# A change to a kernel

A Trainium2 kernel in raw Bass. Each change is traced through the code before it is run; then its result is given, and at the end why.

## The inputs

From the reference program:

~~~python
D_MODEL = 1024
BATCH = 1
SEQ = 512
DEPTH = 1
N_MEM = 256
MIX_WIDTH = D_MODEL
DA_WIDTH = MIX_WIDTH // 2
CV_WIDTH = MIX_WIDTH - DA_WIDTH
DA_HEADS = 4
DA_VDIM = DA_WIDTH // DA_HEADS
DA_QKDIM = DA_VDIM // 2
ROT_DIM = DA_QKDIM // 4
ROPE_THETA = 500000.0
Q_BLOCK = 128
CV_KERNEL = 31
X_HEADS = 4
X_HEAD_DIM = D_MODEL // X_HEADS
D_FF = 2816
FFN_KERNEL = 3
EPS = 1e-6
Q_COLS = DA_HEADS * 2 * DA_QKDIM
K_COLS = DA_HEADS * 2 * DA_QKDIM
V_COLS = DA_HEADS * DA_VDIM
CV_COLS = 2 * CV_WIDTH
IN_COLS = Q_COLS + K_COLS + V_COLS + CV_COLS
SB_HEADS = 8
SB_HEAD_DIM = 128
SB_WIDTH = SB_HEADS * SB_HEAD_DIM
SB_BLOCK = 128
GDN_HEADS = 8
GDN_HEAD_DIM = 128
GDN_WIDTH = GDN_HEADS * GDN_HEAD_DIM
GDN_CONV = 4
GDN_CHUNK = 64
PEER_HEADS = 8
PEER_N_KEYS = 128
PEER_N_EXPERTS = PEER_N_KEYS * PEER_N_KEYS
PEER_D_KEY = 256
PEER_HALF = PEER_D_KEY // 2
PEER_TOPK = 16
PEER_TOKEN_BLOCK = 128
IN_WIDTH = 3 * SB_WIDTH + 3 * GDN_WIDTH + GDN_WIDTH + 2 * GDN_HEADS + 2 * D_MODEL
def setup_inputs(seed=0):
    out = dict(first_inputs(seed))
    for name, value in second_inputs(seed + 1).items():
        if name != "x":
            out[name + "_2"] = value
    return out
def setup_inputs(seed=0):
    import zlib
    import numpy as np
    out = dict(_drawn_inputs(seed))
    spreads = {}
    factors = {'subln_g': 3.09,
     'cv_ln_g': 3.518,
     'cv_ln_b': 3.933,
     'norm_cross_g': 8.0,
     'norm_mem_g': 7.666,
     'norm_ffn_g': 2.794,
     'mix_norm_w_2': 2.962,
     'sb_q_norm_w_2': 25.807,
     'sb_k_norm_w_2': 25.842,
     'gdn_out_norm_w_2': 15.914,
     'ffn_norm_w_2': 26.24}
    for name, (base, spread) in spreads.items():
        noise = np.random.default_rng([zlib.crc32(name.encode()), seed]).standard_normal(out[name].shape)
        drawn = base * np.exp(spread * noise) if base else spread * noise
        out[name] = __import__('jax').numpy.asarray(drawn.astype(out[name].dtype))
    for name, factor in factors.items():
        out[name] = (out[name] * factor).astype(out[name].dtype)
    return out
~~~

## The kernel

This version passes the check below. Parts that the changes do not touch are left out, as marked.

~~~python
import math
from contextlib import ExitStack
import numpy as np
import concourse.bass as bass
from concourse import mybir
P = 128
F32 = mybir.dt.float32
F32R = mybir.dt.float32r
U32 = mybir.dt.uint32
I32 = mybir.dt.int32
ALU = mybir.AluOpType
ACT = mybir.ActivationFunctionType
AX = mybir.AxisListType.X
D = 1024
S = 512
KB = D // P
TB = S // P
# ... lines 18 to 22 left out
NH2 = 8
GROUPS = 16
EARLY = 12
# ... lines 26 to 45 left out
TILE = {}
# ... lines 47 to 50 left out
    TILE[_name] = _at
    _at += _n
N_TILES = _at
RAWS, HIS, LOS = 3, 3, 2
BANK, BEFORE_IN_BANK = [], []
# ... lines 56 to 62 stand in the diff
    r = np.arange(P)
    def put(name, a):
# ... lines 65 to 94 left out
        self.eng, self.sem, self.n = eng, sem, 0
# ... lines 96 to 99 left out
class Side:
    def __init__(self, eng, sems, barrier_name, others):
        self.eng, self.sems = eng, sems
        self.n = {}
        self.phase, self.me, self.others = 0, barrier_name, others
    def wait(self, name, k=1):
        self.n[name] = self.n.get(name, 0) + k
        self.eng.wait_ge(self.sems(name), self.n[name])
    def at(self, name, value):
        if value > 0:
            self.eng.wait_ge(self.sems(name), value)
    def made(self, name):
        k = self.n.get("made " + name, 0)
        self.n["made " + name] = k + 1
        return k
    def prime(self, name, k=1):
        self.eng.drain().then_inc(self.sems(name), k)
    def arrive(self):
        self.phase += 1
        self.eng.drain().then_inc(self.sems(self.me), 1)
    def meet(self):
        self.arrive()
        for o in self.others:
            self.eng.wait_ge(self.sems(o), self.phase)
def build(nc, a, first=True, second=True):
    with ExitStack() as ctx:
        sem_of = {}
        def sems(name):
            if name not in sem_of:
                sem_of[name] = ctx.enter_context(nc.semaphore(name))
            return sem_of[name]
        def sb(name, shape, dt=F32, on=None):
            return (on or ctx).enter_context(nc.sbuf_tensor("sb_" + name, shape, dt))
        ps = [ctx.enter_context(nc.psum_tensor(f"bank{i}", [P, 512], F32)) for i in range(8)]
        cst = sb("consts", [P, N_CONST])
        par = sb("params", [P, N_PARAM])
        xT = sb("xT", [P, KB, S])
# ... lines 137 to 141 left out
        sq = sb("sq", [P, 4, S])
        tmp = sb("tmp", [P, 4, S])
        dg = sb("dg", [P, 2, S])
        st = sb("st", [P, 5, 64])
        def C(name, i=0, n=None):
            o, w = CONSTS[name]
            return cst[:, o + i:o + i + (n or w)]
        def PM(name, i=0, n=1):
# ... lines 150 to 155 stand in the diff
                for more in inner:
                    got.update(more())
            return got
        B = {}
        B.update(over([("kmem", [P, 8, NMEM], F32), ("vmem", [P, MB, D], F32)], (
            lambda: over([("memT", [P, 8, NMEM], F32), ("mH", [P, 8, NMEM], F32R), ("mL", [P, 8, NMEM], F32R),
                          ("vmT", [P, 4, NMEM], F32)]),
            lambda: over([("qkT", [P, 8, S], F32), ("vT", [P, 4, S], F32), ("vtok", [P, TB, S], F32),
                          ("cpad", [P, 4, S + 32], F32), ("cacc", [P, 4, S], F32), ("cos", [P, S], F32),
                          ("sin", [P, S], F32), ("pos", [P, S], I32), ("p", [P, 2, 2, S], F32),
                          ("att", [P, 2, S], F32), ("attT", [P, 2, S], F32), ("oT", [P, 4, S], F32)]),
# ... lines 167 to 176 stand in the diff
                        ("state", [P, 8, P], F32), ("ga", [P, 10, TB, 8], F32)]),)),
                lambda: over([("goH", [P, 8, S], F32R), ("goL", [P, 8, S], F32R), ("gg", [P, 8, S], F32)]))))))
        B.update(over([("slots", [P, 3, S], F32)], (
            lambda: over([("qp", [P, 16, S], F32), ("keys", [P, 16, P], F32), ("work", [P, 256], F32),
# ... lines 181 to 188 left out
        gates, acts = a["gates"], a["acts"]
        block = ctx.enter_context(nc.Block())
        W = a["weights"]
        ident, ones = C("ident"), C("ones")
        def tile_ready(E, t):
            E.eng.wait_ge(sems("tile_done"), t + 1)
        def emptied(E, t):
            E.eng.wait_ge(sems(f"bank_free{BANK[t]}"), BEFORE_IN_BANK[t] + 1)
        def empties(ins, t):
# ... lines 198 to 207 stand in the diff
                for k in range(nk):
                    if when:
                        when(k)
                    square(E, src(g, k), w)
# ... lines 212 to 216 left out
        def root_act(E, m):
            E.wait("var_ready")
            nc.scalar.activation(st[:, 1, 0:m], st[:, 0, 0:m], ACT.Sqrt).then_inc(sems("std_ready"), 1)
        def sum_block(E, first, g=0, nt=TB):
            if first:
                E.at("var_ready", E.made("norm"))
            E.wait("sq_ready")
            i = E.made("sq")
            for t in range(nt):
                o = g * nt + t
                mm = nc.tensor.matmul(ps[2][:, o:o + 1], sq[:, i % 4, t * P:(t + 1) * P], ones[:, 0:1],
                                      start=(first and t == 0), stop=True, skip_group_check=True)
            mm.then_inc(sems("sq_used"), 1)
        def norm_pe(E, groups, nk, src, nt=TB, summed=False, **_):
# ... lines 231 to 236 left out
        def spread_pe(E, w=S):
# ... lines 238 to 241 left out
                             start=True, stop=True).then_inc(sems("rb_ready"), 1)
        def norm_dve(E, chain, groups, nk, src, gain, scale, nt=TB, split=None, dst=None, each="lo_ready"):
# ... lines 244 to 251 left out
        def root_dve(E, chain, groups, nk, scale, nt=TB):
# ... lines 253 to 255 left out
            v.tensor_scalar(st[:, 0, 0:m], ps[2][:, 0:m], scale, EPS, ALU.mult, ALU.add).then_inc(sems("var_ready"), 1)
# ... lines 257 to 262 left out
        def diagonal(E, g, nt=TB):
# ... lines 264 to 269 left out
        def spread_out(E, g, nk, src, gain, w, split, dst, each, held):
            v = nc.vector
            E.wait("rb_ready")
            r = ps[3 + E.made("rbr") % 2][:, 0:w]
            for k in range(nk):
# ... lines 275 to 289 left out
                else:
                    ins.then_inc(sems("rb_used" if k == nk - 1 else each), 1)
# ... lines 292 to 311 stand in the diff
        def hi_part(E, H, w=S):
            E.wait("v_ready")
            i = E.made("v")
            nc.scalar.activation(H, tmp[:, i % 4, 0:w], ACT.Copy).then_inc(sems("hi_ready"), 1)
        def lo_part(E, what, w=S, name="lo_ready"):
            i, (H, L) = what
            E.wait("hi_ready")
            nc.vector.tensor_tensor(L, tmp[:, i % 4, 0:w], H.bitcast(F32), ALU.subtract).then_inc(sems(name), 1)
# ... lines 320 to 326 left out
        NORMS = {
            "mem": dict(groups=1, nk=KB, nt=MB, src=lambda g, k: B["memT"][:, k, :],
                        gain=lambda g, k: PM("norm_mem", k), scale=1.0 / D,
# ... lines 330 to 334 left out
            "heads": dict(groups=4, nk=1, src=lambda g, k: B["oT"][:, g, :], gain=lambda g, k: sc[:, 4:5],
                          scale=1.0 / P, split=lambda g, k: (hH[:, g, :], hL[:, g, :])),
            "ln": dict(groups=1, nk=4, src=lambda g, k: B["cacc"][:, k, :], gain=lambda g, k: PM("ln_g", k),
                       scale=1.0 / 512, dst=lambda g, k: B["cacc"][:, k, :]),
# ... lines 339 to 364 left out
        def second_pe(E, products, products_and_sums, parts_ready, one_tile, turn, h_hi, h_lo):
            pe = E.eng
# ... lines 367 to 375 stand in the diff
                    after(7)
            def turn_values(b):
                emptied(E, TILE["sb_qkv"] + 16 + b)
                E.at("sbv_turned", b - 1)
                for t in range(TB):
                    mm = turn(ps[5 + b % 2][:, t * P:(t + 1) * P], B["sbv"][:, b, t * P:(t + 1) * P])
                mm.then_inc(sems("sbv_turn"), 1)
            tiles_beside_norm("sb_qkv", 8)
# ... lines 384 to 390 stand in the diff
                mm = nc.tensor.matmul(sb_in(4, kb), B["sbk"][:, h, kb * P:(kb + 1) * P],
                                      B["sbq"][:, h, kb * P:S], start=True, stop=True)
                if kb < TB - 1:
                    mm.then_inc(sems("sb_z"), 1)
            def sb_sums(h, kb):
# ... lines 396 to 399 left out
                for later in range(kb + 1, TB):
                    mm = nc.tensor.matmul(sb_in(0, kb)[:, P * (later - kb):], ones,
                                          B["Lp"][:, offs[later]:offs[later] + qw[later]],
# ... lines 403 to 410 stand in the diff
                        sb_scores(h + 1, kb)
# ... lines 412 to 429 stand in the diff
            for t in range(TB):
                mm = turn(ps[5][:, t * P:(t + 1) * P], tmp[:, 0, t * P:(t + 1) * P])
            mm.then_inc(sems("ba_turned"), 1)
            products("gdn_qkv", 8, h_hi, h_lo)
            E.wait("g_ready")
            pe.matmul(ps[6][:, 0:32], C("upi"), B["ga"][:, 1], start=True, stop=True)
            pe.matmul(ps[6][:, 32:64], ones, B["ga"][:, 1], start=True, stop=True).then_inc(sems("g_sums"), 1)
# ... lines 437 to 439 left out
            for tb in range(TB):
                ts = slice(tb * P, (tb + 1) * P)
                E.at("gd_end", 2 * tb)
                for c in range(2):
# ... lines 444 to 450 left out
                    for y in range(2):
                        E.wait("gd_diag")
                        pe.matmul(ps[4 + y][:, :], ones, dg[:, y, :], start=True, stop=True).then_inc(sems("gd_rows"), 1)
                    for x in range(4):
                        pe.matmul(ps[2][:, col(x)], B["gk"][:, 4 * c + x, ts], B["gk"][:, 4 * c + x, ts], start=True, stop=True)
# ... lines 456 to 467 stand in the diff
                        for x in range(4):
                            mm = pe.matmul(ps[X_BANK[c]][:, col(x)], g["N"][:, x], g["T"][:, x] if lv else ident,
                                           start=True, stop=True)
                        mm.then_inc(sems("gd_X"), 1)
                    for c in range(2 if lv else 0):
                        g = G[c]
                        E.wait("gd_Xc")
                        if lv < LEVELS - 1:
                            for x in range(4):
                                mm = pe.matmul(ps[Y_BANK[c]][:, col(x)], g["R"][:, x], g["X"][:, x], start=True, stop=True)
                            mm.then_inc(sems("gd_Y"), 1)
# ... lines 479 to 484 stand in the diff
                    mm.then_inc(sems("gd_kS"), 1)
# ... lines 486 to 491 left out
                for c in range(2):
# ... lines 493 to 498 left out
                    for x in range(4):
# ... lines 500 to 509 stand in the diff
            E.arrive()
            products("wq", 16, h_hi, h_lo, ready=parts_ready)
            E.meet()
            t0 = TILE["peer"]
            pe.wait_ge(sems("keys_in"), 16)
            def key_scores(u):
                tb, h = u // 8, u % 8
# ... lines 517 to 551 left out
            def v_tile(t, z, group):
                one_tile(t, lambda k: B["pzH"][:, z, k, :], lambda k: B["pzL"][:, z, k, :],
                         ready=None if group is None else lambda k: E.at("pz_ready", 8 * group + k + 1))
# ... lines 555 to 566 left out
        def second_act(E, eng, copy_tiles, squares_behind):
            if not first:
                eng.wait_ge(sems("x_in"), 16)
            def normed(k):
                if first and k < KB - 1:
                    E.wait("x_normed")
                elif first:
# ... lines 574 to 579 stand in the diff
                emptied(E, TILE["sb_qkv"] + at - 1)
# ... lines 581 to 589 stand in the diff
                    E.at("sb_a", TB * (h - 1))
# ... lines 591 to 594 left out
                    act.activation(t_all, t_all, ACT.Exp, scale=-1.0).then_inc(sems("sb_step"), 1)
                    E.wait("sb_step")
# ... lines 597 to 614 stand in the diff
            copy_tiles("ba", 1, lambda b: tmp[:, 0, :])
            ga = lambda n: B["ga"][:, n]
            E.wait("ba_raw")
            act.activation(ga(0), ga(8), ACT.Sigmoid).then_inc(sems("ga_act"), 1)
            act.activation(ga(2), ga(9), ACT.Abs).then_inc(sems("ga_step"), 1)
            E.wait("ga_step")
            act.activation(ga(2), ga(2), ACT.Exp, scale=-1.0).then_inc(sems("ga_step"), 1)
# ... lines 622 to 624 left out
            for i in range(24):
                if i == 9:
                    E.wait("gc_ready")
# ... lines 628 to 642 stand in the diff
                for c in range(2):
                    g = G[c]
                    E.eng.wait_ge(sems("gd_rows"), 2 * (2 * tb + c) + 1)
                    E.at("gd_end", 2 * tb)
# ... lines 647 to 652 stand in the diff
                        act.activation(G[c]["X"], bank4(X_BANK[c]), ACT.Copy).then_inc(sems("gd_Xc"), 1)
                for c in range(2):
# ... lines 655 to 670 stand in the diff
            E.meet()
            squares_behind("out2")
            norm_act(E, squared=True, **NORMS["ffn2"])
# ... lines 674 to 678 left out
            def early_gelu(n):
# ... lines 680 to 682 left out
                act.activation(sq[:, slot, :], bank(t), ACT.Gelu).then_inc(sems(f"bank_free{BANK[t]}"), 1)
                emptied(E, t)
                eng.dma_start(acts[n], sq[:, slot, :]).then_inc(sems(f"spilled{slot}"), 16)
            def keep_slots(tb):
                for c in range(3):
                    E.wait("slots_turned")
                    act.activation(B["slots"][:, c, tb * P:(tb + 1) * P], ps[4 + c][:, 0:P], ACT.Copy).then_inc(sems("slots_copied"), 1)
# ... lines 690 to 745 left out
            for i in range(EARLY):
                for e in range(8):
                    E.eng.wait_ge(sems("pz_v"), 8 * (LATE + i) + e + 1)
                    act.activation(B["pzH"][:, (i + 1) % 2, e, :], tmp[:, e % 4, :], ACT.Copy).then_inc(sems("pz_hi"), 1)
# ... lines 750 to 752 left out
        def second_dve(E, eng, chain, add_tiles):
            chain(v.tensor_scalar(sc[:, 5:6], PM("sbq"), P ** -0.5, None, ALU.mult))
# ... lines 755 to 760 left out
            for b in range(9):
                if b < 8:
                    norm_beside_dve(E, chain, b, **NORMS["sb_k"])
                if b:
                    E.wait("sbv_turn")
# ... lines 766 to 771 stand in the diff
                    for m, o, i in parts:
                        z, t_z = ps[4 + m][:, i], sb_t[h % 2][:, o]
                        E.at("sb_S", 3 * h)
                        chain(v.scalar_tensor_tensor(out=B["Lp"][:, o], in0=z, scalar=0.0, in1=t_z, op0=ALU.max, op1=ALU.add))
                        v.scalar_tensor_tensor(out=t_z, in0=z, scalar=0.0, in1=t_z, op0=ALU.min, op1=ALU.subtract).then_inc(sems("sb_ls"), 1)
                        if m == 2:
                            d = slice(offs[3], offs[3] + P)
# ... lines 779 to 784 stand in the diff
                        E.wait("sb_a")
                        w_d = sb_a[(h - 1) % 2][:, d]
                        v.tensor_tensor(w_d, w_d, C("ups"), ALU.mult).then_inc(sems("sb_am"), 1)
                if h < NH2:
                    for n, (m, o, i) in enumerate(parts):
                        l_a = sb_t[h % 2][:, o]
# ... lines 791 to 801 stand in the diff
                E.wait("sb_gate")
                empties(v.tensor_tensor(B["merged"][:, b, :], B["merged"][:, b, :], bank(t), ALU.mult), t)
# ... lines 804 to 808 left out
            v.tensor_tensor(ga(9), bt[:, :, 8:16], PM("dt", 0, 8).unsqueeze(1).to_broadcast([P, TB, 8]), ALU.add).then_inc(sems("ba_raw"), 1)
# ... lines 810 to 814 left out
            for i in range(24):
                if i == 8:
# ... lines 817 to 820 left out
                    v.tensor_tensor(ga(5), ga(4), ga(2), ALU.subtract).then_inc(sems("gc_ready"), 1)
# ... lines 822 to 839 left out
            bank4 = lambda m: ps[m][:, :].rearrange("p (x t) -> p x t", x=4)
            d4 = lambda m: dg[:, m, :].rearrange("p (x t) -> p x t", x=4)
            wide = lambda ap: ap.unsqueeze(1).to_broadcast(bc)
            for tb in range(TB):
                ts = slice(tb * P, (tb + 1) * P)
                gs = lambda m, c: B["ga"][:, m, tb, 4 * c:4 * c + 4].unsqueeze(2).to_broadcast(bc)
                def next_level(c, lv):
                    g = G[c]
                    v.tensor_tensor(g["N"], g["LT"], wide(C("levels", lv * P, P)), ALU.mult).then_inc(sems("gd_N"), 1)
                for c in range(2):
# ... lines 850 to 852 left out
                    v.tensor_tensor(d4(0), wide(C("upi")), gs(1, c), ALU.mult).then_inc(sems("gd_diag"), 1)
                    v.tensor_tensor(d4(1), wide(ident), gs(0, c), ALU.mult).then_inc(sems("gd_diag"), 1)
                    E.wait("gd_er")
# ... lines 856 to 869 stand in the diff
                    E.wait("gd_setup")
                    next_level(c, 0)
                for lv in range(LEVELS):
                    for c in range(2):
                        g = G[c]
                        E.eng.wait_ge(sems("gd_X"), 14 * tb + 2 * lv + c + 1)
                        if lv == 0:
                            v.tensor_tensor(g["T"], wide(ident), bank4(X_BANK[c]), ALU.subtract).then_inc(sems("gd_T"), 1)
                            v.tensor_tensor(g["R"], wide(ident), g["N"], ALU.subtract).then_inc(sems("gd_R"), 1)
# ... lines 879 to 881 left out
                    for c in range(2 if lv else 0):
                        g = G[c]
                        if lv < LEVELS - 1:
                            E.wait("gd_Y")
                            v.tensor_tensor(g["T"], g["T"], bank4(Y_BANK[c]), ALU.subtract).then_inc(sems("gd_T"), 1)
                        E.wait("gd_YT")
                        v.tensor_tensor(g["R"], g["R"], bank4(X_BANK[c]), ALU.subtract).then_inc(sems("gd_R"), 1)
                for c in range(2):
# ... lines 890 to 892 left out
                    v.tensor_tensor(g["N"], g["N"], g["vb"], ALU.add).then_inc(sems("gd_rhs"), 1)
                for c in range(2):
                    h = slice(4 * c, 4 * c + 4)
                    E.wait("gd_o")
                    chain(v.tensor_copy(B["gq"][:, h, ts], bank4(4 + c)))
# ... lines 898 to 900 left out
                    v.tensor_tensor(st8, st8, bank4(6 + c), ALU.add).then_inc(sems("gd_end"), 1)
            E.meet()
            def gated_lo(g):
# ... lines 904 to 917 stand in the diff
                E.wait("hi_ready")
                v.tensor_tensor(hL[:, b, :], B["merged"][:, b, :], hH[:, b, :].bitcast(F32), ALU.subtract).then_inc(sems("merged_parts"), 1)
            for b in range(8):
# ... lines 921 to 923 left out
                empties(v.tensor_tensor(tmp[:, b % 4, :], bank(t), B["gg"][:, b, :], ALU.mult), t)
                emptied(E, t)
                v.tensor_tensor(B["merged"][:, b, :], B["merged"][:, b, :], tmp[:, b % 4, :], ALU.add).then_inc(sems("merged"), 1)
                if b:
# ... lines 928 to 933 stand in the diff
            E.meet()
            u8 = lambda o: slice(8 * o, 8 * o + 8)
            for u in range(32):
                tb, h = u // 8, u % 8
# ... lines 938 to 1039 left out
        def _(sp):
# ... lines 1041 to 1044 left out
            sp.dma_start(xT[:], a["xT"].rearrange("(k p) t -> p k t", p=P)).then_inc(sems("x_in"), 16)
# ... lines 1046 to 1050 left out
        def _(pool):
            for t in range(N_TILES):
                pool.wait_ge(sems(f"raw_in{t % RAWS}"), 16 * (t // RAWS) + 16)
                if t >= HIS:
                    pool.wait_ge(sems("tile_done"), t - HIS + 1)
# ... lines 1056 to 1059 left out
                    pool.wait_ge(sems("tile_done"), t - LOS + 1)
                nc.gpsimd.tensor_tensor(wL[:, t % LOS, :], raw[:, t % RAWS, :], wH[:, t % HIS, :].bitcast(F32),
                                        ALU.subtract).then_inc(sems("weights_lo"), 1)
        @block.tensor
        def _(pe):
# ... lines 1065 to 1071 left out
            def one_tile(t, H, L, w=S, ready=None):
                pe.wait_ge(sems("weights_lo"), t + 1)
                if BEFORE_IN_BANK[t]:
                    pe.wait_ge(sems(f"bank_free{BANK[t]}"), BEFORE_IN_BANK[t])
                for k in range(8):
                    if ready:
                        ready(k)
                    mm = three(bank(t, w), t, H(k), L(k), k, k == 0, k == 7)
                mm.then_inc(sems("tile_done"), 1)
            def parts_ready(k):
                if k < KB - 1:
                    E.wait("h_ready")
                else:
                    E.at("rb_used", E.n["made rb"])
            def products(name, n, H, L, w=S, at=0, ready=None):
                t0 = TILE[name] + at
# ... lines 1088 to 1098 stand in the diff
            h_lo = lambda k: hL[:, k, :]
            pe.wait_ge(sems("consts_in"), 32)
            if first:
# ... lines 1102 to 1122 left out
                for b in range(4):
                    one_tile(TILE["in_qkv"] + 8 + b, h_hi, h_lo,
                             ready=lambda k: exchange(2 * b + k // 5) if k in (4, 7) else None)
# ... lines 1126 to 1168 left out
                spread = E.n["made rb"] - 1
# ... lines 1170 to 1212 left out
                for t in range(t0, t0 + 22):
                    pe.wait_ge(sems("weights_lo"), t + 1)
                    for k in range(8):
                        d, f = divmod(8 * (t - t0) + k, FFB)
                        if d == 0:
# ... lines 1218 to 1231 stand in the diff
            else:
                E.meet()
        @block.scalar
        def _(eng):
            E = side(eng, "act")
            eng.wait_ge(sems("consts_in"), 32)
            def copy_tiles(name, n, to, w=S, at=0, func=ACT.Copy):
                for b in range(n):
                    t = TILE[name] + at + b
                    tile_ready(E, t)
                    empties(act.activation(to(b), bank(t, w), func), t)
# ... lines 1243 to 1249 stand in the diff
                eng.wait_ge(sems("mem_in"), 16)
                norm_act(E, **NORMS["mem"])
                copy_tiles("ckv", 8, lambda b: B["kmem"][:, b, :], NMEM)
# ... lines 1253 to 1265 left out
                act.activation(B["cos"][:], B["att"][:, 0, :], ACT.Sin, scale=0.5).then_inc(sems("sines"), 1)
# ... lines 1267 to 1314 left out
                for u in range(17):
# ... lines 1316 to 1321 left out
                    if u >= 1:
# ... lines 1323 to 1326 left out
                        act.activation(B["pxT"][:, h % 2, :, i * P:(i + 1) * P],
                                                ps[4 + w % 2][:, 0:NMEM].rearrange("p (m t) -> p m t", m=MB),
                                                ACT.Copy).then_inc(sems("attT"), 1)
                        if i == TB - 1:
                            for b in range(2):
                                E.wait("xo")
                                act.activation(hH[:, 2 * h + b, :], ps[6 + b][:, :], ACT.Copy).then_inc(sems("xo_hi"), 1)
# ... lines 1334 to 1337 left out
                for i in range(FFB + 2):
# ... lines 1339 to 1344 left out
                    if 1 <= i <= FFB:
                        E.eng.wait_ge(sems("ffn_conv"), 2 * (i - 1) + 2)
                        s = (i - 1) % 2
                        act.activation(sq[:, 2 * s, :], sq[:, 2 * s, :], ACT.Silu).then_inc(sems("ffn_silu"), 1)
                    if i >= 2:
                        hi_part(E, B["zH"][:, i - 2, :])
# ... lines 1351 to 1357 stand in the diff
            else:
                E.meet()
            eng.dma_start(a["out"].rearrange("(k p) t -> p k t", p=P), xT[:]).then_inc(sems("out_stored"), 16)
            eng.wait_ge(sems("out_stored"), 16)
        @block.vector
        def _(eng):
# ... lines 1364 to 1366 left out
            def add_tiles(name, n=8):
                for b in range(n):
# ... lines 1369 to 1374 stand in the diff
                    v.tensor_reduce(sc[:, n:n + 1], tmp[:, n, 0:64], AX, ALU.add).then_inc(sems("lam_sums"), 1)
# ... lines 1376 to 1504 left out
                for i in range(FFB + 2):
# ... lines 1506 to 1520 left out
                    if 1 <= i <= FFB:
# ... lines 1522 to 1525 left out
                        v.tensor_tensor(tmp[:, n % 4, :], sq[:, 2 * s, :], sq[:, 2 * s + 1, :], ALU.mult).then_inc(sems("v_ready"), 1)
# ... lines 1527 to 1530 left out
                for d in range(8):
                    if d % 4 == 3:
                        tile_ready(E, TILE["down"] + (22 * (d + 1)) // 8 - 1)
# ... lines 1534 to 1539 stand in the diff
                    E.meet()
# ... lines 1541 to 1547 left out
def first_weights(i):
    w_in, ckv, up, down = i["w_in"][0], i["w_ckv"][0], i["w_up"][0], i["w_down"][0]
    u = pack(w_in[:, 1536:])
    ups = pack(up)
# ... lines 1552 to 1587 left out
def kernel(**inputs):
# ... lines 1589 to 1595 left out
    a["gates"] = nc.dram_tensor("gates", (TG, P, P, 32), F32, kind="Internal").ap()
    a["acts"] = nc.dram_tensor("acts", (8 * EARLY, P, S), F32, kind="Internal").ap()
# ... lines 1598 to 1600 left out
~~~

## The check

Each version is built for the chip and then run in the instruction-level simulator with its race detector on. The run must end, and the outputs must be finite and agree with the reference within bounds. A version can fail by a data race, a semaphore race, a deadlock, NaN or inf, wrong values, a read of memory that it has not written, or a refusal by the build. The simulator fills memory that was never written with NaN and refuses most reads of bytes that still belong to an earlier tile.

## Change 1, to the kernel above

~~~diff
--- before.py
+++ after.py
@@ -56,7 +56,8 @@
 for _t in range(N_TILES):
     _down, _conv = 0 <= _t - TILE["down"] < 22, 0 <= _t - TILE["gdn_qkv"] < 24
     _gate = 0 <= _t - TILE["gate_sb"] < 8
-    BANK.append(None if _down else 7 if _gate else (0, 1, 7)[_t % 3] if _conv else _t % 2)
+    _z = 0 <= _t - TILE["z"] < 8
+    BANK.append(None if _down else (7, 0)[(_t - TILE["z"]) % 2] if _z else 7 if _gate else (0, 1, 7)[_t % 3] if _conv else _t % 2)
     BEFORE_IN_BANK.append(0 if _down else BANK[:_t].count(BANK[_t]))
 def constants():
     c = np.zeros((P, N_CONST), np.float32)
@@ -150,6 +151,7 @@
             return par[:, PARAMS[name][0] + i:PARAMS[name][0] + i + n]
         ss = sb("ss", [P, 2, 16])
         sc = sb("sc", [P, 16])
+        sb("gap", [P, 16])
         def over(spec, inner=()):
             with ExitStack() as e:
                 got = {n: sb(n, s, d, on=e) for n, s, d in spec}
@@ -167,10 +169,9 @@
             lambda: over([("qx", [P, 8, S], F32), ("px", [P, 2, NMEM], F32), ("pxT", [P, 2, MB, S], F32)]))))
         B.update(over([("zH", [P, FFB, S], F32R), ("zL", [P, FFB, S], F32R), ("uab", [P, 2, 2, S + 2], F32)]))
         B.update(over([("merged", [P, 8, S], F32)], (
-            lambda: over([("sbq", [P, 8, S], F32)], (
-                lambda: over([("sbk", [P, 8, S], F32), ("sbv", [P, 8, S], F32), ("sbvt", [P, TB, D], F32),
-                              ("sbt", [P, 2, 1280], F32), ("Lp", [P, 1280], F32)]),
-                lambda: over([("oH", [P, 8, S], F32R), ("oL", [P, 8, S], F32R)]))),
+            lambda: over([("sbq", [P, 8, S], F32), ("sbk", [P, 8, S], F32), ("sbv", [P, 8, S], F32), ("sbvt", [P, TB, D], F32),
+                          ("sbt", [P, 2, 1280], F32), ("Lp", [P, 1280], F32)]),
+            lambda: over([("oL", [P, 8, S], F32R), ("past_sbk", [P, 8, S], F32), ("oH", [P, 8, S], F32R)]),
             lambda: over([("gq", [P, 8, S], F32)], (
                 lambda: over([("gk", [P, 8, S], F32), ("gv", [P, 8, S], F32)], (
                     lambda: over([(f"gd{i}", [P, 4, P], F32) for i in range(10)] + [
@@ -198,10 +199,28 @@
             ins.then_inc(sems(f"bank_free{BANK[t]}"), 1)
         def bank(t, w=S):
             return ps[BANK[t]][:, 0:w]
-        def square(E, x, w=S):
+        def square(E, x, w=S, ready="sq_ready"):
             i = E.made("sq")
             E.at("sq_used", i - 3)
-            nc.scalar.activation(sq[:, i % 4, 0:w], x, ACT.Square).then_inc(sems("sq_ready"), 1)
+            nc.scalar.activation(sq[:, i % 4, 0:w], x, ACT.Square).then_inc(sems(ready), 1)
+        def add_square(E, b):
+            used = E.n.get("sq_used", 0)
+            E.wait("sq_early")
+            if b == 1:
+                E.at("rb_ready", E.n["made diag"])
+                v.tensor_tensor(dg[:, 0, :], sq[:, 0, :], sq[:, 1, :], ALU.add).then_inc(sems("sq_used"), 2)
+            elif b:
+                E.eng.wait_ge(sems("sq_used"), used + b)
+                v.tensor_tensor(dg[:, 0, :], dg[:, 0, :], sq[:, b % 4, :], ALU.add).then_inc(sems("sq_used"), 1)
+        def sum_added(E):
+            E.at("var_ready", E.n.get("made norm", 0))
+            E.n["made sq"] += KB - 1
+            E.eng.wait_ge(sems("sq_used"), E.n["made sq"])
+            for t in range(TB):
+                nc.tensor.matmul(ps[2][:, t:t + 1], dg[:, 0, t * P:(t + 1) * P], ones[:, 0:1], start=(t == 0), stop=True,
+                                 skip_group_check=True)
+            E.made("norm")
+            sum_block(E, False)
         def norm_act(E, groups, nk, src, nt=TB, split=False, squared=False, when=None, **_):
             w = nt * P
             for g in range(0 if squared else groups):
@@ -292,20 +311,22 @@
             if split:
                 while held:
                     lo_part(E, held.pop(0), w, "rb_used" if len(held) == 0 else each)
-        def norm_beside_pe(E, b, k):
-            for n in (2 * (b % 4), 2 * (b % 4) + 1) if k == 6 else ():
-                if b < 4:
-                    sum_block(E, n == 0, n)
-                else:
+        def spread_beside(b, at):
+            return (2 * (b - at), 2 * (b - at) + 1) if at <= b < at + 4 else ()
+        def norm_beside_pe(E, b, k, at=3):
+            if k == 6:
+                for g in range(4 * b, 4 * b + 4) if b < 2 else ():
+                    sum_block(E, g == 0, g)
+                for _ in spread_beside(b, at):
                     spread_pe(E)
         def norm_beside_act(E, b, src):
-            for g in (2 * b, 2 * b + 1) if b < 4 else ():
+            for g in range(4 * b, 4 * b + 4) if b < 2 else ():
                 square(E, src(g, 0))
-        def norm_beside_dve(E, chain, b, groups, nk, src, gain, scale, dst):
-            if b == 4:
+        def norm_beside_dve(E, chain, b, groups, nk, src, gain, scale, dst, at=3):
+            if b == 2:
                 root_dve(E, chain, groups, nk, scale)
                 diagonal(E, 0)
-            for g in (2 * b - 8, 2 * b - 7) if b >= 4 else ():
+            for g in spread_beside(b, at):
                 if g + 1 < groups:
                     diagonal(E, g + 1)
                 spread_out(E, g, nk, src, gain, S, None, dst, None, None)
@@ -367,9 +388,9 @@
             norm_pe(E, **NORMS["mix2"])
             E.arrive()
             products("sb_qkv", 8, h_hi, h_lo, ready=parts_ready)
-            def tiles_beside_norm(name, at=0, after=None):
+            def tiles_beside_norm(name, at=0, after=None, spread=3):
                 for b in range(8):
-                    one_tile(TILE[name] + at + b, h_hi, h_lo, ready=lambda k: norm_beside_pe(E, b, k))
+                    one_tile(TILE[name] + at + b, h_hi, h_lo, ready=lambda k: norm_beside_pe(E, b, k, spread))
                     if after and b:
                         after(b - 1)
                 if after:
@@ -384,7 +405,6 @@
             tiles_beside_norm("sb_qkv", 16, turn_values)
             E.arrive()
             E.at("rb_used", E.n["made rb"])
-            E.eng.wait_ge(sems("sbv_turned"), 8)
             def sb_scores(h, kb):
                 E.at("sb_L", 3 * h - min(kb, 2))
                 E.at("sb_ls", 3 * h - min(kb, 2))
@@ -403,8 +423,11 @@
                                           start=False, stop=True, skip_group_check=True)
                 if kb < TB - 1:
                     mm.then_inc(sems("sb_S"), 1)
+            one_tile(TILE["gate_sb"], h_hi, h_lo)
+            E.eng.wait_ge(sems("sbv_turned"), 8)
             for kb in reversed(range(TB)):
                 sb_scores(0, kb)
+            one_tile(TILE["gate_sb"] + 1, h_hi, h_lo)
             for h in range(NH2 + 1):
                 for kb in reversed(range(TB)):
                     if h + 1 < NH2:
@@ -412,18 +435,17 @@
                     if h < NH2:
                         sb_sums(h, kb)
                 if h >= 1:
-                    E.at("sb_o_copied", h - 1)
+                    E.at("sb_o_parts", h - 1)
                     E.at("sb_am", TB * h)
                     for kb in range(TB):
                         mm = nc.tensor.matmul(ps[3][:, P * kb:S], B["sbvt"][:, kb, (h - 1) * P:h * P],
                                               sb_a[(h - 1) % 2][:, offs[kb]:offs[kb] + qw[kb]], start=(kb == 0), stop=True,
                                               skip_group_check=True)
                     mm.then_inc(sems("sb_o"), 1)
-                    one_tile(TILE["gate_sb"] + h - 1, h_hi, h_lo)
-            E.arrive()
-            E.arrive()
-            E.wait("sb_o_parts", 8)
-            products("branch_sb", 8, lambda k: B["oH"][:, k, :], lambda k: B["oL"][:, k, :])
+                if h < 5 or h == NH2:
+                    one_tile(TILE["gate_sb"] + min(h + 2, 7), h_hi, h_lo)
+            products("branch_sb", 8, lambda k: B["oH"][:, k, :], lambda k: B["oL"][:, k, :],
+                     ready=lambda k: E.eng.wait_ge(sems("sb_o_parts"), k + 1))
             E.arrive()
             products("ba", 1, h_hi, h_lo)
             emptied(E, TILE["ba"])
@@ -456,12 +478,18 @@
                     for x in range(4):
                         mm = pe.matmul(ps[3][:, col(x)], B["gk"][:, 4 * c + x, ts], B["gq"][:, 4 * c + x, ts], start=True, stop=True)
                     mm.then_inc(sems("gd_kk"), 1)
+                    if c == 0:
+                        one_tile(TILE["z"] + 2 * tb, h_hi, h_lo)
                 for lv in range(LEVELS):
                     for c in range(2):
                         g = G[c]
+                        if lv == 0 and c == 1:
+                            E.eng.wait_ge(sems("gd_kw"), 2 * tb + 2)
+                            one_tile(TILE["z"] + 2 * tb + 1, h_hi, h_lo)
                         E.wait("gd_N")
                         if lv == 0 and c == 1:
-                            E.at("gd_setup", 2 * tb + 2)
+                            E.eng.wait_ge(sems("gd_setup"), 2 * tb + 2)
+                            emptied(E, TILE["z"] + 2 * tb)
                         if lv:
                             E.wait("gd_T")
                             E.at("gd_R", 14 * tb + 2 * (lv - 1) + c + 1)
@@ -479,6 +507,7 @@
                         for x in range(4):
                             mm = pe.matmul(ps[X_BANK[c]][:, col(x)], g["X"][:, x], g["R"][:, x], start=True, stop=True)
                         mm.then_inc(sems("gd_YT"), 1)
+                emptied(E, TILE["z"] + 2 * tb + 1)
                 for c in range(2):
                     for x in range(4):
                         mm = pe.matmul(ps[c][:, col(x)], B["gk"][:, 4 * c + x, ts], B["state"][:, 4 * c + x], start=True, stop=True)
@@ -500,10 +529,9 @@
                         mm = pe.matmul(ps[6 + c][:, col(x)], g["kw"][:, x], g["X"][:, x], start=True, stop=True)
                     mm.then_inc(sems("gd_S"), 1)
             E.arrive()
-            tiles_beside_norm("z")
-            products("gate_gdn", 8, h_hi, h_lo)
-            E.eng.wait_ge(sems("gz_done"), 8)
-            products("branch_gdn", 8, lambda k: B["goH"][:, k, :], lambda k: B["goL"][:, k, :])
+            tiles_beside_norm("gate_gdn", spread=2)
+            products("branch_gdn", 8, lambda k: B["goH"][:, k, :], lambda k: B["goL"][:, k, :],
+                     ready=lambda k: E.eng.wait_ge(sems("gz_done"), k + 1))
             E.arrive()
             products_and_sums("out2", ready=lambda k: E.wait("merged_parts"))
             norm_pe(E, summed=True, **NORMS["ffn2"])
@@ -574,6 +602,7 @@
                     E.at("rb_used", 1 + 1 + 4 + 1 + 1 + 1 + 1)
             norm_act(E, when=normed, **NORMS["mix2"])
             E.meet()
+            eng.dma_start(acts[0:8].rearrange("k p s -> p k s"), xT[:]).then_inc(sems("x_kept"), 16)
             copy_tiles("sb_qkv", 8, lambda b: B["sbq"][:, b, :])
             for at, name, norm in ((8, "sbk", "sb_q"), (16, "sbv", "sb_k")):
                 emptied(E, TILE["sb_qkv"] + at - 2)
@@ -581,9 +610,10 @@
                 for b in range(8):
                     norm_beside_act(E, b, NORMS[norm]["src"])
                     copy_tiles("sb_qkv", 1, lambda _: B[name][:, b, :], at=at + b)
-                    if b == 3:
+                    if b == 1:
                         root_act(E, 8 * TB)
             E.meet()
+            copy_tiles("gate_sb", 1, lambda _: B["merged"][:, 0, :])
             for h in range(NH2 + 2):
                 if h < NH2:
                     t_all = sb_t[h % 2]
@@ -597,18 +627,14 @@
                     act.activation(t_all, t_all, ACT.Ln, bias=1.0).then_inc(sems("sb_t"), 1)
                 if h >= 2:
                     E.wait("sb_o")
-                    act.activation(B["sbq"][:, h - 2, :], ps[3][:, :], ACT.Copy).then_inc(sems("sb_o_copied"), 1)
+                    act.activation(B["oH"][:, h - 2, :], ps[3][:, :], ACT.Copy).then_inc(sems("sb_o_hi"), 1)
                 if 1 <= h <= NH2:
                     for m, o, i in parts:
                         E.wait("sb_la")
                         E.at("sb_o", h - 2)
                         act.activation(sb_a[(h - 1) % 2][:, o], sb_t[(h - 1) % 2][:, o], ACT.Exp).then_inc(sems("sb_a"), 2 if m == 2 else 1)
-                if h >= 2:
-                    copy_tiles("gate_sb", 1, lambda _: B["merged"][:, h - 2, :], at=h - 2)
-            E.meet()
-            for h in range(NH2):
-                act.activation(B["oH"][:, h, :], B["sbq"][:, h, :], ACT.Copy).then_inc(sems("hi_ready"), 1)
-            E.meet()
+                if h < 6 or h == NH2 + 1:
+                    copy_tiles("gate_sb", 1, lambda _: B["merged"][:, min(h + 1, 7), :], at=min(h + 1, 7))
             for b in range(8):
                 act.activation(B["merged"][:, b, :], B["merged"][:, b, :], ACT.Sigmoid).then_inc(sems("sb_gate"), 1)
             E.meet()
@@ -628,15 +654,14 @@
                     act.activation(ga(3), ga(2), ACT.Exp)
                     act.activation(ga(6), ga(5), ACT.Exp)
                     act.activation(ga(7), ga(4), ACT.Exp).then_inc(sems("ga_act"), 1)
-                if i >= 8:
-                    if i % 8 < 4:
-                        E.eng.wait_ge(sems("g_silu"), i // 8 * 8 - 8 + 2 * (i % 8) + 2)
-                    norm_beside_act(E, i % 8, NORMS["l2_q" if i < 16 else "l2_k"]["src"])
-                    if i % 8 == 3:
-                        root_act(E, 8 * TB)
+                if 7 <= i < 23 and (i + 1) % 8 < 2:
+                    E.eng.wait_ge(sems("g_silu"), (i + 1) // 8 * 8 - 4 + 4 * ((i + 1) % 8))
+                    norm_beside_act(E, (i + 1) % 8, NORMS["l2_q" if i < 15 else "l2_k"]["src"])
                 emptied(E, TILE["gdn_qkv"] + i)
                 to = B[("gq", "gk", "gv")[i // 8]][:, i % 8, :]
                 act.activation(to, to, ACT.Silu).then_inc(sems("g_silu"), 1)
+                if i >= 8 and i % 8 == 1:
+                    root_act(E, 8 * TB)
             E.meet()
             bank4 = lambda m: ps[m][:, :].rearrange("p (x t) -> p x t", x=4)
             for tb in range(TB):
@@ -647,6 +672,9 @@
                     act.activation(g["er"], bank4(4), ACT.Exp).then_inc(sems("gd_er"), 1)
                     E.wait("gd_dT")
                     act.activation(g["X"], g["X"], ACT.Exp).then_inc(sems("gd_dTe"), 1)
+                    if tb == 0 and c == 0:
+                        E.eng.wait_ge(sems("x_kept"), 16)
+                    copy_tiles("z", 1, lambda _: xT[:, 2 * tb + c, :], at=2 * tb + c, func=ACT.Silu)
                 for lv in range(1, LEVELS):
                     for c in range(2):
                         E.eng.wait_ge(sems("gd_X"), 14 * tb + 2 * lv + c + 1)
@@ -655,16 +683,15 @@
                     E.wait("gd_v")
                     act.activation(G[c]["X"], bank4(2 + c), ACT.Copy).then_inc(sems("gd_vc"), 1)
             E.meet()
-            for b in range(9):
-                if b < 8:
-                    norm_beside_act(E, b, NORMS["gdn"]["src"])
-                    copy_tiles("z", 1, lambda _: B["gg"][:, b, :], at=b, func=ACT.Silu)
-                if b == 3:
+            for b in range(8):
+                norm_beside_act(E, b, NORMS["gdn"]["src"])
+                copy_tiles("gate_gdn", 1, lambda _: B["gg"][:, b, :], at=b, func=ACT.Sigmoid)
+                if b == 1:
                     root_act(E, 8 * TB)
-                for g in (2 * b - 10, 2 * b - 9) if b >= 5 else ():
+                for g in spread_beside(b, 3):
                     E.eng.wait_ge(sems("gz"), g + 1)
                     act.activation(B["goH"][:, g, :], B["gq"][:, g, :], ACT.Copy).then_inc(sems("hi_ready"), 1)
-            copy_tiles("gate_gdn", 8, lambda b: B["gg"][:, b, :], func=ACT.Sigmoid)
+            eng.dma_start(xT[:], acts[0:8].rearrange("k p s -> p k s")).then_inc(sems("x_back"), 16)
             for b in range(8):
                 E.wait("merged")
                 act.activation(hH[:, b, :], B["merged"][:, b, :], ACT.Copy).then_inc(sems("hi_ready"), 1)
@@ -766,6 +793,9 @@
                     v.tensor_copy(B["sbvt"][:, :, (b - 1) * P:b * P],
                                   ps[5 + (b - 1) % 2][:, :].rearrange("p (t d) -> p t d", t=TB)).then_inc(sems("sbv_turned"), 1)
             E.meet()
+            def output_lo(h):
+                E.wait("sb_o_hi")
+                v.tensor_tensor(B["oL"][:, h, :], ps[3][:, :], B["oH"][:, h, :].bitcast(F32), ALU.subtract).then_inc(sems("sb_o_parts"), 1)
             for h in range(NH2 + 1):
                 if h < NH2:
                     E.wait("sb_t")
@@ -779,6 +809,8 @@
                             chain(v.tensor_tensor(B["Lp"][:, d], B["Lp"][:, d], C("ups"), ALU.mult))
                         d = slice(offs[m], offs[m] + P)
                         v.tensor_tensor(B["Lp"][:, d], B["Lp"][:, d], C("ups"), ALU.mult).then_inc(sems("sb_L"), 1)
+                if h >= 2:
+                    output_lo(h - 2)
                 if h >= 1:
                     for kb in reversed(range(TB)):
                         d = slice(offs[kb], offs[kb] + P)
@@ -791,11 +823,7 @@
                         E.at("sb_ls", 3 * h + n + 1)
                         E.wait("sb_S")
                         v.tensor_tensor(l_a, l_a, ps[m][:, i], ALU.subtract).then_inc(sems("sb_la"), 1)
-            E.meet()
-            for h in range(NH2):
-                E.wait("hi_ready")
-                v.tensor_tensor(B["oL"][:, h, :], B["sbq"][:, h, :], B["oH"][:, h, :].bitcast(F32), ALU.subtract).then_inc(sems("sb_o_parts"), 1)
-            E.meet()
+            output_lo(7)
             for b in range(8):
                 t = TILE["branch_sb"] + b
                 tile_ready(E, t)
@@ -856,14 +884,13 @@
                     chain(v.tensor_tensor(g["X"], bank4(4), gs(2, c), ALU.subtract))
                     v.tensor_scalar(g["X"], g["X"], 0.0, None, ALU.min).then_inc(sems("gd_dT"), 1)
                     E.wait("gd_turned")
-                    chain(v.tensor_tensor(g["kw"], bank4(0), gs(6, c), ALU.mult))
+                    v.tensor_tensor(g["kw"], bank4(0), gs(6, c), ALU.mult).then_inc(sems("gd_kw"), 1)
                     chain(v.tensor_tensor(g["vb"], bank4(1), gs(0, c), ALU.mult))
                     chain(v.tensor_tensor(g["er"], g["er"], B["gq"][:, h, ts], ALU.mult))
                     E.wait("gd_kk")
                     E.wait("gd_dTe")
                     chain(v.tensor_tensor(g["LT"], bank4(2), g["X"], ALU.mult))
                     chain(v.tensor_tensor(g["aT"], bank4(3), g["X"], ALU.mult))
-                    chain(v.tensor_tensor(g["LT"], g["LT"], wide(C("ups")), ALU.mult))
                     chain(v.tensor_tensor(g["aT"], g["aT"], wide(C("upi")), ALU.mult))
                     E.eng.wait_ge(sems("gd_rows"), 2 * (2 * tb + c) + 2)
                     v.tensor_tensor(g["LT"], g["LT"], bank4(5), ALU.mult).then_inc(sems("gd_setup"), 1)
@@ -904,14 +931,14 @@
                 E.wait("hi_ready")
                 v.tensor_tensor(B["goL"][:, g, :], B["gq"][:, g, :], B["goH"][:, g, :].bitcast(F32), ALU.subtract).then_inc(sems("gz_done"), 1)
             for b in range(8):
-                norm_beside_dve(E, chain, b, **NORMS["gdn"])
-                for g in (2 * b - 8, 2 * b - 7) if b >= 4 else ():
+                norm_beside_dve(E, chain, b, at=2, **NORMS["gdn"])
+                for g in spread_beside(b, 2):
                     if g >= 2:
                         gated_lo(g - 2)
                     if g % 2 == 0:
                         E.at("rb_used", E.n["made rbr"])
                     emptied(E, TILE["z"] + g)
-                    v.tensor_tensor(B["gq"][:, g, :], B["gq"][:, g, :], B["gg"][:, g, :], ALU.mult).then_inc(sems("gz"), 1)
+                    v.tensor_tensor(B["gq"][:, g, :], B["gq"][:, g, :], xT[:, g, :], ALU.mult).then_inc(sems("gz"), 1)
             gated_lo(6)
             gated_lo(7)
             def merged_lo(b):
@@ -928,6 +955,7 @@
                     merged_lo(b - 1)
             merged_lo(7)
             E.meet()
+            E.eng.wait_ge(sems("x_back"), 16)
             add_tiles("out2")
             norm_dve(E, chain, **NORMS["ffn2"])
             E.meet()
@@ -1088,11 +1116,8 @@
                 for b in range(n):
                     one_tile(t0 + b, H, L, w, ready=None if b else ready)
             def products_and_sums(name, ready=None):
-                for b in range(KB + 2):
-                    if b < KB:
-                        one_tile(TILE[name] + b, h_hi, h_lo, ready=None if b else ready)
-                    if b >= 2:
-                        sum_block(E, b == 2)
+                products(name, KB, h_hi, h_lo, ready=ready)
+                sum_added(E)
             def turn(out, in_):
                 return nc.tensor.transpose(out, in_, ident)
             h_hi = lambda k: hH[:, k, :]
@@ -1218,14 +1243,12 @@
                             E.eng.wait_ge(sems("z_parts"), f + 1)
                         if f == 0 and d >= 2:
                             E.at("down_taken", d - 1)
-                        if f == 4 and d >= 1:
-                            sum_block(E, d == 1)
                         mm = three(ps[3 + d % 2][:, :], t, B["zH"][:, f, :], B["zL"][:, f, :], k, f == 0, f == FFB - 1)
                         if k == 7:
                             mm.then_inc(sems("tile_done"), 1)
                         elif f == FFB - 1:
                             mm.then_inc(sems("down"), 1)
-                sum_block(E, False)
+                sum_added(E)
                 norm_pe(E, summed=True, **NORMS["final"])
             if second:
                 second_pe(E, products, products_and_sums, parts_ready, one_tile, turn, h_hi, h_lo)
@@ -1243,7 +1266,7 @@
             def squares_behind(name):
                 for b in range(KB):
                     emptied(E, TILE[name] + b)
-                    square(E, xT[:, b, :])
+                    square(E, xT[:, b, :], ready="sq_early" if b < KB - 1 else "sq_ready")
             if first:
                 E.wait("lam_sums", 2)
                 act.activation(sc[:, 2:4], sc[:, 0:2], ACT.Exp).then_inc(sems("lam_exp"), 1)
@@ -1351,7 +1374,7 @@
                 E.meet()
                 for d in range(8):
                     E.eng.wait_ge(sems("down_taken"), d + 1)
-                    square(E, xT[:, d, :])
+                    square(E, xT[:, d, :], ready="sq_early" if d < KB - 1 else "sq_ready")
                 norm_act(E, squared=True, **NORMS["final"])
             if second:
                 second_act(E, eng, copy_tiles, squares_behind)
@@ -1369,6 +1392,8 @@
                     t = TILE[name] + b
                     tile_ready(E, t)
                     empties(v.tensor_tensor(xT[:, b, :], xT[:, b, :], bank(t), ALU.add), t)
+                    if b:
+                        add_square(E, b - 1)
             if first:
                 for n in range(2):
                     chain(v.tensor_tensor(tmp[:, n, 0:64], PM("lam", 128 * n, 64), PM("lam", 128 * n + 64, 64), ALU.mult))
@@ -1534,6 +1559,8 @@
                     else:
                         E.wait("down")
                     v.tensor_tensor(xT[:, d, :], xT[:, d, :], ps[3 + d % 2][:, :], ALU.add).then_inc(sems("down_taken"), 1)
+                    if d:
+                        add_square(E, d - 1)
                 norm_dve(E, chain, **NORMS["final"])
                 E.at("rb_used", 1 + 1 + 4 + 1 + 1 + 1 + 1)
                 if not second:
~~~

### Trace

1. The hunks, in order.
- Tile map: `z` tiles go to banks 7, 0, 7, 0.
- `gap`: 64 more bytes per partition.
- Overlay: `oL` lies over `sbq`, `past_sbk` over `sbk`, `oH` over `sbv`.
- `square`, `add_square`, `sum_added`: seven squares are summed on VectorE into `dg[:, 0]`; semaphore `sq_early`, bank 2.
- `norm_beside_*`: squares at b 0 and 1, root at 2, spread from 3 (2 for gdn).
- Attention: `gate_sb` tiles are moved, `oH`/`oL` are made from bank 3 inside the loop, two phases go, and `sb_o_hi` replaces `sb_o_copied`.
- GDN: `z` tiles sit inside the chunk loop and are copied to `xT`; `gd_kw` is new; the `ups` multiply on `LT` goes.
- `xT` is saved to `acts[0:8]` and restored: `x_kept`, `x_back`.
- `gate_gdn` runs beside the gdn norm. `products_and_sums`, `down` and `add_tiles` use the added squares.

2. Overlay space. Old peak: `sbq` plus its inner list. The new list holds the same buffers, and `oL`+`past_sbk`+`oH` is 48 KiB, which is smaller. Only 64 bytes are added. Is `sbv` dead when ACT writes `oH[:, 0]`? ACT first does `E.wait("sb_o")`, and PE issues that matmul after `wait_ge(sems("sbv_turned"), 8)`. Closed.
Is `sbq[:, h-2]` dead when `output_lo(h-2)` writes `oL`? Head h-2's scores precede its `sb_o` on PE, and `sb_o_hi` follows `sb_o`. Closed.

3. Bank 3. ACT reads it and increments `sb_o_hi`; VectorE waits for that, reads it and increments `sb_o_parts`. PE at h waits `sb_o_parts` >= h-1. At h=2 that is 1, meaning `output_lo(0)`, whose product was issued at h=1. At h=8 it is 7, meaning `output_lo(6)`. The readers and the writer are ordered.

4. Gate tiles. PE issues 0, then 1, then `min(h + 2, 7)` for h=0..4 (2..6), then 7 at h=8. ACT copies 0, then 1..6 at h=0..5, then 7 at h=9. All use bank 7. Is there a cycle? PE at h=0 needs tile 1 emptied. ACT does that at the end of its h=0, which needs only scores(0) and tile 1, both already issued. In a middle trip, h=4, PE's tile 6 needs tile 5 emptied at ACT's h=4; ACT's h=4 needs PE's h=3 products. No cycle.
`branch_sb` writes banks 0 and 1 after PE has waited `sb_am` 32. VectorE reaches that at h=8, after its last `sb_la` read at h=7. Closed.

5. Phases. Old PE had two extra `E.arrive()`, old ACT two extra `E.meet()`, and old VectorE two extra `E.meet()`. All six are gone, so the counts still agree. What else did those phases hold? `arrive` is `self.eng.drain().then_inc(...)`, so on ACT each also ordered ACT's own writes before its own later reads.
ACT's code at the end of the loop is now, for h=9, `copy_tiles("gate_sb", 1, lambda _: B["merged"][:, min(h + 1, 7), :], at=min(h + 1, 7))`, which writes `merged[:, 7]`. It is directly followed by `act.activation(B["merged"][:, b, :], B["merged"][:, b, :], ACT.Sigmoid)` for b=0..7. Which wait covers the read of each block?
- Blocks 0..6: tile b+1 waits on PE for `bank_free7` from copy b, and ACT waits `tile_ready` for b+1. All seven copies are known complete.
- Block 7: its copy increments `bank_free7`, but ACT never waits for that value before the sigmoid at b=7. The seven sigmoids before it only increment `sb_gate`, and the next `E.meet()` comes after all eight.
So the write and the in-place read of `merged[:, 7]` have no semaphore or drain between them.

6. Does queue order suffice on one engine? The Trainium skill's VectorE page says that the end-of-op flush does not make a same-engine read-after-write safe, and it names a ScalarE accumulator output read stale by the next op. It also says that one intervening op removed the effect on VectorE; here seven lie between, so on silicon stale data is unlikely. The check, however, looks for an ordering. This kernel waits on its own engine at a distance: VectorE does `E.at("sb_ls", 3 * h + n + 1)` after several later instructions, and ACT does `wait_ge(sems("g_silu"), ...)` before squaring blocks silu'd some instructions earlier. ACT also has `emptied(E, TILE["sb_qkv"] + at - 2)` and `at - 1` before it reads `sbq`, exactly the copies that no later tile proves. The sigmoid lacks the matching `emptied`. The suspicion stands.

7. Added squares. At b=1, VectorE waits `rb_ready` for the old readers of `dg`, adds and increments by 2. At b=2 it waits `used + 2`, and at b=6 `used + 6`. Is `used` a stale zero? The base depends on `root_dve`'s waits, which are left out; a wait there for the bank 2 sums would advance it. PE waits for seven more increments, sums `dg`, and then adds the eighth square. Only the first column group has start true; the other columns find cleared bits, and the last `sum_block` accumulates. This agrees with the Trainium skill's PSUM page.

8. GDN banks. `z` tile 2tb in bank 7 follows `E.at("gd_end", 2 * tb)`, so the state read is finished. Tile 2tb+1 in bank 0 waits `gd_kw` 2tb+2, after VectorE's read of bank 0 for c=1. Bank 0 is emptied before `ps[c]` is written. `X_BANK` and `Y_BANK` are in lines left out. ACT's c=1 work needs tile 2tb copied, which PE issued after c=0's products, so there is no cycle. Dropping `ups` on `LT` relies on `levels` masking the rest; that constant is also left out.

9. `xT` save and restore. The save follows a meet. The first `z` copy waits `x_kept` 16. VectorE reads `xT[:, g]` after `emptied`, and ACT has waited `gz` up to 8 (g=0..7 at b=3..6) before it issues the restore. `x_back` 16 is awaited before `add_tiles("out2")`, and the later `acts` spills come after ACT's waits on `out2` being emptied. Shapes agree: 8 x P x S against P x 8 x S. Closed.

10. gdn norm with gates. Squares come at b=0,1, root at ACT b=1, VectorE root at b=2, PE spreads at b=2..5, ACT's `goH` at b=3..6. VectorE b=3 first makes diagonal 3 for PE and only then waits in `gated_lo(0)` for ACT. No cycle. The squares at i=7 wait `g_silu` 4 and at i=8 wait 8, which covers four blocks each.

11. Weighing. The printed deadlock, overlay and count questions close. What remains is ACT's write and read of `merged[:, 7]`, unordered since the meets were removed. It is independent of schedule for a detector that demands completion order within an engine. The forecast is a data race there; the doubt is whether the detector accepts seven intervening activations.

Verdict before the run: it fails with a data race (chance of passing: 36 in 100).

### Result

The version failed with a data race.

~~~text
RaceCondition: Single-core race (core 0)
READ(sb_merged) without proper synchronization with prior op WRITE(sb_merged) which is Activation instruction #467, but this READ is only synchronized with Activation instructions through #465.
Prior Instruction I-21538 : ACT Activation wait:S[tile_done]>=158 out=[dt.float32@sb_merged_set+3584:[[4096, 128], [1, 512]]] in=[dt.float32@bank7_set:[[512, 128], [1, 512]], 0, 1, 0] func=ActivationFunctionType.Copy  update:S[bank_free7]++1
Current Instruction I-21546 : ACT Activation out=[dt.float32@sb_merged_set+3584:[[4096, 128], [1, 512]]] in=[dt.float32@sb_merged_set+3584:[[4096, 128], [1, 512]], 0, 1, 0] func=ActivationFunctionType.Sigmoid  update:S[sb_gate]++1
~~~

## Trying a fix

Step 5 found it. Instruction #467 is the copy with `bank_free7` into offset 3584, which is `merged[:, 7]`; I-21546 is the sigmoid at b=7, synchronized only through #465. Step 6 names the cure: an `emptied` for the last gate tile before the sigmoids.

~~~diff
--- before.py
+++ after.py
@@ -636,4 +636,5 @@
                 if h < 6 or h == NH2 + 1:
                     copy_tiles("gate_sb", 1, lambda _: B["merged"][:, min(h + 1, 7), :], at=min(h + 1, 7))
+            emptied(E, TILE["gate_sb"] + 7)
             for b in range(8):
                 act.activation(B["merged"][:, b, :], B["merged"][:, b, :], ACT.Sigmoid).then_inc(sems("sb_gate"), 1)
~~~

The wait needs the increment of the copy of tile 7 itself, issued just before, so it orders that write ahead of the sigmoid and cannot deadlock. The copies of tiles 0 to 6 are already proved. No count or space changes. The remaining risk is a fault hidden behind this one: the `z` banks in the chunk loop, the dropped `ups`, or the base `used` in `add_square`, all resting partly on left-out lines. Chance of passing: 68 in 100.

The patched version passed the check.

The pass confirms that this missing wait was the only fault that the check finds; the patched version was not run on a chip. The patch cures it and keeps every part of the change. Only the sigmoid at b=7 needs the wait; placed before the loop, it also holds back the first seven, which read blocks that are already proved.

## Why change 1 failed

The rule that decides the case is the message's: a read must be synchronised with a prior write on its own engine. Before the change, the two `E.meet()` calls after the loop drained ACT. The Trainium skill's VectorE page likewise denies that queue order protects a same-engine read-after-write, but one intervening op removed the effect that it measured on VectorE, and seven activations lie between here, so harm on a chip is unclear.

The trace in hindsight. Steps 5 and 6 decided it, and the wait that step 6 found missing is the one that the patched version adds. The result settles step 11's doubt: the race detector does not accept seven intervening activations as an order. Step 7 rested on `root_dve` lines left out. Step 8 left `X_BANK`, `Y_BANK` and the `levels` constant unseen. The pass of the patched version, which keeps both parts, shows that neither fails in the simulator.

To carry over. When a phase barrier that includes a drain is removed, check each pair of accesses to the same bytes that it ordered, across engines and also on one engine, above all the last trip of a loop, whose completion no later tile's wait proves.
